# A change to a kernel

A Trainium2 kernel in raw Bass. Each change is traced through the code before it is run; then its result is given, and at the end why.

## The inputs

From the reference program:

~~~python
D_MODEL = 1024
BATCH = 1
SEQ = 256
DEPTH = 2
HEAD_DIM = 64
GROUP_WIDTH = D_MODEL // 2
GROUP_HEADS = GROUP_WIDTH // HEAD_DIM
RW_HEADS = GROUP_HEADS
RW_DIM = GROUP_WIDTH
DECAY_LORA = 64
AAA_LORA = 64
GATE_LORA = 128
RW_GN_EPS = 64e-5
MLA_HEADS = GROUP_HEADS
MLA_NOPE = HEAD_DIM
MLA_ROPE = HEAD_DIM // 2
MLA_V = HEAD_DIM
MLA_Q_RANK = D_MODEL // 4
MLA_KV_RANK = D_MODEL // 8
FOX_HEADS = GROUP_HEADS
FOX_DIM = GROUP_WIDTH
MOBA_HEADS = GROUP_HEADS
MOBA_DIM = GROUP_WIDTH
MOBA_BLOCK = 256
MOBA_TOPK = 3
MOBA_Q_CHUNK = 32
Q_BLOCK = 128
ROPE_THETA = 10000.0
NORM_EPS = 1e-6
D_FF = 256 * ((8 * D_MODEL // 3 + 255) // 256)
N_EXPERTS = 8
TOP_K = 2
D_EXPERT = 7 * D_MODEL // 2
RW_SIZES = (RW_DIM, RW_DIM, RW_DIM, DECAY_LORA, AAA_LORA, GATE_LORA)
RW_COLS = sum(RW_SIZES)
MLA_SIZES = (MLA_Q_RANK, MLA_KV_RANK, MLA_ROPE)
IN0_COLS = RW_COLS + sum(MLA_SIZES)
FOX_SIZES = (FOX_DIM, FOX_DIM, FOX_DIM, FOX_HEADS)
FOX_COLS = sum(FOX_SIZES)
D_MIX = D_MODEL
def setup_inputs(seed=0):
    out = dict(first_inputs(seed))
    for name, value in second_inputs(seed + 1).items():
        if name != "x":
            out[name + "_2"] = value
    return out
def setup_inputs(seed=0):
    import zlib
    import numpy as np
    out = dict(_drawn_inputs(seed))
    spreads = {}
    factors = {'rw_lnx_b_0': 2.743,
     'mla_qnorm_0': 2.702,
     'norm_gain_2': 4.323,
     'conv_b_2': 3.519,
     'gate_a_b_2': 35.868,
     'gate_x_b_2': 26.529}
    for name, (base, spread) in spreads.items():
        noise = np.random.default_rng([zlib.crc32(name.encode()), seed]).standard_normal(out[name].shape)
        drawn = base * np.exp(spread * noise) if base else spread * noise
        out[name] = __import__('jax').numpy.asarray(drawn.astype(out[name].dtype))
    for name, factor in factors.items():
        out[name] = (out[name] * factor).astype(out[name].dtype)
    return out
~~~

## The kernel

This version passes the check below. Parts that the changes do not touch are left out, as marked.

~~~python
from contextlib import ExitStack
import itertools
import numpy as np
import concourse.bass as bass
from concourse import mybir
F32 = mybir.dt.float32
F32R = mybir.dt.float32r
BF16 = mybir.dt.bfloat16
I32 = mybir.dt.int32
ALU = mybir.AluOpType
ACT = mybir.ActivationFunctionType
AX_X = mybir.AxisListType.X
P = 128
T = 256
# ... lines 15 to 19 left out
GW = NH * HD
GC = GW // P
E = 8
RING = 5
DEEP = 7
SLOT = 2048
SLOT_COLS = SLOT // DC
N_IN0, N_OUT, N_FFN, N_IN1 = 9, 4, 33, 12
# ... lines 28 to 32 left out
N_EARLY = N_IN0 + N_OUT + N_FFN + N_IN1 + N_OUT
N_MOE = E * MOE_SLOTS
N_IN2 = 14
N_LATE = 2 * (N_IN2 + N_OUT)
# ... lines 37 to 99 left out
PARAMS = dict(
    gains=8 * DC, mu=14, w0=GC, a0=GC, kkp=GC, kap=GC, rkp=GC, lnxg=GC, lnxb=GC,
    qnorm=2, kvnorm=1, wa2=GW, g2=GW, wuq=2 * NH * P, wukv=NH * P + GW,
    foxbf=1, wf=DC * NH, router=DC * E, convw=2 * 2 * 4, convb=4, gab=4, gxb=4, lam=4,
    gaw=2 * 2 * P, gxw=2 * 2 * P)
def program(nc, x_dram, const_dram, param_dram, w_dram, out_dram, const_at):
    ctx = ExitStack()
    with ctx:
        def sb(name, cols, dt=F32):
            return ctx.enter_context(nc.sbuf_tensor(name, [P, cols], dt))
        def sem(name):
            return ctx.enter_context(nc.semaphore(name))
        with nc.sbuf_tensor("weight_ring", [P, DEEP * SLOT], F32) as ring:
# ... lines 113 to 119 stand in the diff
        split_ring = [sb(f"split_ring{i}", SLOT, F32R) for i in range(DEEP)]
        whi = split_ring[RING:]
        with nc.sbuf_tensor("attention_qk", [P, 2 * NH * T], F32) as mla_qk:
            pass
        uhi_ = sb("operand_high", DC * T, F32R)
        ulo_ = sb("operand_low", DC * T, F32R)
        hT_ = sb("hT", DC * T)
        with nc.sbuf_tensor("moe_down_high0", [P, SLOT], F32R) as down_high0:
            pass
        with nc.sbuf_tensor("late_y_low", [P, DC * T], F32R) as ylo_:
            pass
        yc_ = sb("ycat", DC * T)
        with ExitStack() as over:
            yhi = over.enter_context(nc.sbuf_tensor("expert_out_high", [P, D], F32R))
            ylo = over.enter_context(nc.sbuf_tensor("expert_out_low", [P, D], F32R))
        with nc.sbuf_tensor("late_y_high", [P, DC * T], F32R) as yhi_:
# ... lines 136 to 142 left out
        with ExitStack() as over:
            over.enter_context(nc.sbuf_tensor("parameters_start", [P, par_at["wa2"][0]], F32))
            late_high = [over.enter_context(nc.sbuf_tensor(f"late_high{i}", [P, SLOT], F32R)) for i in range(2)]
        with ExitStack() as over:
            over.enter_context(nc.sbuf_tensor("parameters_first", [P, par_at["wa2"][0]], F32))
            pair_high1 = over.enter_context(nc.sbuf_tensor("moe_pair_high1", [P, 2 * SLOT], F32R))
# ... lines 149 to 153 left out
        ARENA = 15872
        with nc.sbuf_tensor("arena", [P, ARENA], F32) as arena:
            pass
        with ExitStack() as over:
            over.enter_context(nc.sbuf_tensor("arena_start", [P, ARENA - 4 * SLOT - 4 * 512 - T], F32))
            ohT = over.enter_context(nc.sbuf_tensor("onehot_turned", [P, T], F32R))
            hhi = [over.enter_context(nc.sbuf_tensor(f"hidden_high{i}", [P, 512], F32R)) for i in range(2)]
            hlo = [over.enter_context(nc.sbuf_tensor(f"hidden_low{i}", [P, 512], F32R)) for i in range(2)]
            pair_high0 = over.enter_context(nc.sbuf_tensor("moe_pair_high0", [P, 2 * SLOT], F32R))
            down_high1 = over.enter_context(nc.sbuf_tensor("moe_down_high1", [P, SLOT], F32R))
            down_low.append(over.enter_context(nc.sbuf_tensor("moe_down_low1", [P, SLOT], F32R)))
# ... lines 165 to 167 left out
        def high_buffer(n, late):
            if not late and n >= N_IN0:
                return (late_high[0], late_high[1], whi[1], whi[0])[(n - N_IN0) % 4]
# ... lines 171 to 176 left out
        u_parts, y_parts = (uhi, ulo), [x[:, :].rearrange("p (c t) -> p c t", c=DC) for x in (yhi_, ylo_)]
        xhi, xlo = [[x[:, i * D:(i + 1) * D].rearrange("p (c s) -> p c s", c=DC) for i in range(2)] for x in (uhi_, ulo_)]
        ycat = yc_[:, :].rearrange("p (c t) -> p c t", c=DC)
# ... lines 180 to 186 left out
        def col(name, i):
            a, _ = par_at[name]
            return par[:, a + i:a + i + 1]
# ... lines 190 to 192 left out
            def take(self, n):
                a = self.at
                self.at += n
                assert self.at <= ARENA, self.at
                return arena[:, a:a + n]
        def chunks(ap, c):
            return ap.rearrange("p (c t) -> p c t", c=c)
        banks = [ctx.enter_context(nc.psum_tensor(f"bank{i}", [P, 512], F32)) for i in range(8)]
# ... lines 201 to 208 left out
        high = [sem("weights_high_ready"), sem("late_weights_high_ready")]
# ... lines 210 to 212 left out
        names = ("std_ready", "h_ready", "y_ready",
# ... lines 214 to 216 left out
                 "gn_sq", "gn_std", "gn_inv", "kk_sq", "kk_std", "kk_inv", "mix_ready", "lerp_out", "attended", "raw_ready", "lerp_in", "std_done", "latent",
# ... lines 218 to 226 left out
                 "act_hi", "act_lo", "moe_xh", "moe_h", "moe_tr", "moe_hh", "ffn_h", "ffn_hh", "moe_act", "moe_vec", "ffn_gate", "ffn_gu", "ffn_sig", "ffn_hid", "ffn_down", "out_ready")
        S = {n: sem(n) for n in names}
# ... lines 229 to 240 left out
            def take(self, eng):
                eng.wait_ge(self.filled, self.nc + 1)
                return banks[self.which[self.nc % len(self.which)]]
            def free(self, ins):
                ins.then_inc(self.freed, 1)
                self.nc += 1
                return self.nc
        A = Channel((0, 1, 6, 7), sem("psum_for_scalar"), sem("scalar_read_psum"))
        V = Channel((2, 3, 4, 5), sem("psum_for_vector"), sem("vector_read_psum"))
        late_A = Channel((), sem("turned_for_scalar"), sem("scalar_read_turned"))
        early_out = Channel((), sem("out_for_vector"), sem("vector_read_out"))
        class Step:
            def __init__(self, eng, chain):
                self.eng, self.chain, self.n, self.said = eng, chain, 0, {}
            def own(self, ins):
                self.n += 1
                ins.then_inc(self.chain, 1)
                self.eng.wait_ge(self.chain, self.n)
            def lone(self, ins):
                self.n += 1
                ins.then_inc(self.chain, 1)
            def settle(self):
                self.eng.wait_ge(self.chain, self.n)
            def say(self, ins, name):
                self.said[name] = self.said.get(name, 0) + 1
                ins.then_inc(S[name], 1)
            def wait_said(self, name):
                self.eng.wait_ge(S[name], self.said[name])
        pieces_of = {1: 0, 2: 4, 3: 8, 6: 12, 7: 16}
        def gain_of(k, c):
            return late_gain[:, c:c + 1] if k == 5 else col("gains", k * DC + c)
# ... lines 272 to 277 left out
        vml = ar.take(TT * GW).rearrange("p (a n) -> p a n", a=TT)
        assert ar.at == NH * 512
        rw_v = chunks(ar.take(GC * T), GC)
        g_ = chunks(ar.take(GC * T), GC)
        vtok = ar.take(TT * GW).rearrange("p (a n) -> p a n", a=TT)
        head_std = ar.take(T)[0:NH]
        Sbd = ar.take(GW).rearrange("p (c n) -> p c n", c=GC)
# ... lines 285 to 293 left out
        def mixed(slot):
            if slot == 6:
                return rw_dl
            return rw_v[:, 2 * slot - 8:2 * slot - 6, :] if slot >= 4 else rw_rk[:, 2 * slot:2 * slot + 2, :]
        qh = chunks(mla_qk[:, 0:NH * T], NH)
        kh = chunks(mla_qk[:, NH * T:2 * NH * T], NH)
        qlat = chunks(yc_[:, 0:2 * T], 2)
        kvl, kpe = yc_[:, 2 * T:3 * T], yc_[:, 3 * T:4 * T]
        att_area = arena[:, ARENA - (NL + 4) * 384:ARENA]
        att = Arena(ARENA - (NL + 4) * 384)
        Lg = [att.take(384) for _ in range(NL)]
        PTs = [att.take(384) for _ in range(4)]
        before = Arena(ARENA - (NL + 4) * 384)
        shifted = [before.take(2 * (T + 1)).rearrange("p (j t) -> p j t", j=2) for _ in range(2)]
        std_q, std_kv, kpe_sin, kpe_cos = [before.take(T) for _ in range(4)]
        inv0 = before.take(T)
        raw = [before.take(2 * T) for _ in range(2)]
        assert before.at <= ARENA
        rt1, rt2 = att_area[:, 0:2 * T], att_area[:, 2 * T:4 * T]
        KR = scratch_b[:, 2048:4096].rearrange("p (c a k t) -> p c a k t", c=GC, a=TT, k=2)
        Bs = chunks(scratch_b[:, 4096:5120], GC)
        Ks = chunks(scratch_b[:, 5120:6144], GC)
# ... lines 316 to 323 stand in the diff
        E1, E2, E3 = cs, csx, logd
        kk = chunks(scratch_b[:, 0:GC * T], GC)
        AT0, AT1 = arena[:, DECAYS:DECAYS + NH * 384], arena[:, 0:NH * 384]
        AT = [x.rearrange("p (h q s) -> p h q s", h=NH, q=3) for x in (AT0, AT1)]
        BLOCK0, BLOCK1 = DECAYS + NH * 384, NH * 384
# ... lines 329 to 342 left out
        fv = a1.take(TT * GW).rearrange("p (a n) -> p a n", a=TT)
        mq = chunks(a1.take(GC * T), GC)
        mk = chunks(a1.take(GC * T), GC)
        mv = a1.take(TT * GW).rearrange("p (a n) -> p a n", a=TT)
        inv2 = a1.take(T)
        fz, fe, fl, fd, fnd = [a1.take(T) for _ in range(5)]
# ... lines 349 to 354 left out
        rank, selm, ex, comb, posm = [am.take(TT * E) for _ in range(5)]
# ... lines 356 to 362 left out
        sigb = [am.take(2 * T) for _ in range(2)]
        hf = [am.take(2 * T) for _ in range(2)]
        inv1 = am.take(T)
        xg = chunks(mla_qk[:, 0:DC * T], DC)
# ... lines 367 to 370 left out
        hv = ah.take(TT * GW).rearrange("p (a n) -> p a n", a=TT)
        gate = chunks(ah.take(DC * T), DC)
        cq, ck = [chunks(ah.take(2 * T), 2) for _ in range(2)]
# ... lines 374 to 377 left out
        lr, li, lt = [chunks(ah.take(2 * T), 2) for _ in range(3)]
        la, lu, lq = lr, li, bx
        zl, zb = [ah.take(4 * 384).rearrange("p (h n) -> p h n", h=4) for _ in range(2)]
        zw = zb
        LOGITS = ah.at
        late_Lg = [ah.take(384) for _ in range(NH)]
# ... lines 384 to 392 left out
        cos_late, sin_late = yc_[:, 0:T], yc_[:, T:2 * T]
# ... lines 394 to 400 left out
        LATE_ORDER = (8, 10, 11, 0, 1, 2, 3, 12, 4, 5, 9, 13, 6, 7) + tuple(range(N_IN2, N_IN2 + N_OUT))
# ... lines 402 to 413 left out
        def early_row(n):
            if n < N_IN0:
                return IN0_ORDER[n]
            at = N_IN0 + N_OUT + N_FFN
# ... lines 418 to 441 left out
        block = ctx.enter_context(nc.Block())
        @block.tensor
        def _(pe):
            wn = [0, 0]
# ... lines 446 to 456 left out
            operand = {"pieces": 0, "first": {}}
            def operand_split(order=range(DC), pieces=2):
                for i in range(pieces):
                    operand["first"][order[i * DC // pieces]] = operand["pieces"] + i + 1
                operand["pieces"] += pieces
            def operand_piece(c):
                if c in operand["first"]:
                    pe.wait_ge(S["act_lo"], operand["first"].pop(c))
            def project(ch, late=0, order=range(DC), x=u_parts):
                n = wn[late]
                h, l = parts(n, late, DC)
                bank = ch.claim(pe)[:, :].rearrange("p (j t) -> p j t", j=2)
                pe.wait_ge(high[late], n + 1)
                for j in range(2):
                    cols = slice(j * P, (j + 1) * P)
                    for i, c in enumerate(order):
                        operand_piece(c)
                        mm(bank[:, j, :], h[:, c, cols], x[0][:, c, :], start=(i == 0), stop=False)
                        mm(bank[:, j, :], h[:, c, cols], x[1][:, c, :], start=False, stop=False)
                    pe.wait_ge(split[late], n + 1)
                    for i, c in enumerate(order):
                        last = mm(bank[:, j, :], l[:, c, cols], x[0][:, c, :], start=False, stop=(i == DC - 1))
                consumed[late, n] = (ch.filled, ch.fill(last))
                wn[late] += 1
            def project_tok(ch, late=0):
                n = wn[late]
# ... lines 483 to 485 left out
                for a in range(TT):
                    rows = slice(a * P, (a + 1) * P)
# ... lines 488 to 495 left out
                wn[late] += 1
# ... lines 497 to 510 left out
            def project_first(ch, order=range(DC), x=u_parts, late=0):
                n = wn[late]
# ... lines 513 to 526 left out
                wn[late] += 1
# ... lines 528 to 562 left out
            operand_split(pieces=4)
# ... lines 564 to 574 left out
            project(V)
            project(V)
            project(V)
# ... lines 578 to 586 left out
            project(V)
            project(V)
            pe.wait_ge(S["kk_sq"], 1)
            head_sums([sq_[:, (GC + c) * T:(GC + c + 1) * T] for c in range(GC)])
            project(V)
# ... lines 592 to 598 left out
            project(V)
            project(V)
# ... lines 601 to 607 left out
            for a in range(TT):
                bank = A.claim(pe)
                A.fill(mm(bank[:, :], kvl[:, a * P:(a + 1) * P], wukv[:, NH * P:NH * P + GW]))
            project(V)
# ... lines 612 to 633 left out
            for a in range(TT):
                bank = A.claim(pe)
                for c in range(GC):
                    last = tr(bank[:, c * P:(c + 1) * P], rw_v[:, c, a * P:(a + 1) * P])
# ... lines 638 to 687 left out
            def heads(h):
                return slice(h * HD, (h + 1) * HD)
# ... lines 690 to 700 left out
            def solved(a, x, between):
                u = A.claim(pe, 1)
                pe.wait_ge(S[f"inverse{a}"], len(LEVELS) + 1)
                pe.wait_ge(S["solve_x_taken"], a + 1)
                for h in range(NH):
                    last = mm(u[0:HD, heads(h)], DmT[a][0:HD, h, :], Xn[0:HD, heads(h)])
                last.then_inc(S["solve_u"], 1)
                between[0]()
                pe.wait_ge(S["solve_u_taken"], a + 1)
                for h in range(NH):
                    last = mm(x[HD:P, heads(h)], ATb[a][0:HD, h, HD:P], Ut[0:HD, heads(h)], start=False)
                nx = A.fill(last)
                between[1]()
                pe.wait_ge(A.freed, nx)
                for h in range(NH):
                    last = mm(u[HD:P, heads(h)], DmT[a][HD:P, h, :], Xn[HD:P, heads(h)])
                return A.fill(last)
# ... lines 718 to 727 left out
            def outputs_ended(a, bank):
                for h in range(NH):
                    last = mm(rows_out(bank, h), Ut[:, heads(h)], AT[a][:, h, 2, :], start=False)
                return A.fill(last)
            def centred(a, y_filled):
                bank = A.claim(pe)
                pe.wait_ge(A.freed, y_filled)
                A.fill(mm(bank[:, :], C("centre"), yT[:, :, a * P:(a + 1) * P]))
# ... lines 736 to 740 left out
                pe.wait_ge(S["gn_inv"], a + 1)
                for c in range(GC):
                    last = mm(bank[:, c * P:(c + 1) * P], of_head(c), head_std[:, 0:P])
                V.fill(last)
            def out_projection(k, late=0, order=range(DC), pieces=2, x=u_parts, slots=N_OUT):
                operand_split(order, pieces)
# ... lines 747 to 753 stand in the diff
                n = first_out + i
                if bank_ahead is not None:
                    pe.wait_ge(split[0], n + 1)
                    bank = V.claim(pe, bank_ahead)[:, :]
                    mm(bank, zero16[:, :], zero16[:, 0:1].broadcast_to([P, 512]), stop=False)
                    out_banks[i] = bank.rearrange("p (j t) -> p j t", j=2)
                h, l = parts(n, 0, DC)
                cols = slice(j * P, (j + 1) * P)
                for c in cs_:
# ... lines 763 to 769 stand in the diff
                bank = A.claim(pe)
                for c in range(GC):
                    last = tr(bank[:, c * P:(c + 1) * P], src[:, c, 0:P])
                A.fill(last)
            diagonal(1)
            pairs = iter(itertools.product(range(TT), range(NH)))
            for _ in range(2):
                decayed(*next(pairs))
            for n in range(len(LEVELS)):
# ... lines 779 to 784 left out
                for _ in range(2):
                    if n < len(LEVELS) - 1 or _ == 0:
                        decayed(*next(pairs))
            x0 = right_side(0)
            joined(1)
            def state_begun():
                bank = cleared(V.claim(pe))
                for c in range(GC):
# ... lines 793 to 830 stand in the diff
                    n = k + g
                    pe.wait_ge(split[0], n + 1)
                    h, l = parts(n, 0, DC)
                    bank = banks[2 * g + step % 2]
                    if step == 0 and g == 0:
                        pe.wait_ge(A.freed, A.np)
                        mm(bank[:, :], zero16[:, :], zero16[:, 0:1].broadcast_to([P, 512]), stop=False)
                        for c in range(DC):
                            operand_piece(c)
                            for j in range(2):
                                cols = slice(j * P, (j + 1) * P)
# ... lines 842 to 850 left out
                    for j in range(2):
                        cols = slice(j * P, (j + 1) * P)
# ... lines 853 to 858 left out
            def ffn_down(n, step):
# ... lines 860 to 863 left out
                for f in range(2):
                    for c in range(DC):
                        cols = slice(c * P, (c + 1) * P)
# ... lines 867 to 870 left out
            def ffn_last_down(n, step):
# ... lines 872 to 875 left out
                for c in range(DC):
                    cols = slice(c * P, (c + 1) * P)
# ... lines 878 to 883 left out
            w0 = wn[0]
# ... lines 885 to 891 left out
            wn[0] += N_FFN
            ffn_last_down(wn[0] - 1, FFN_STEPS - 1)
            operand_split(pieces=4)
# ... lines 895 to 904 left out
            project(V)
# ... lines 906 to 912 left out
            project(V)
# ... lines 914 to 949 left out
            project(V)
# ... lines 951 to 959 left out
            project(V)
# ... lines 961 to 966 left out
            project(V)
# ... lines 968 to 977 left out
            project(V)
# ... lines 979 to 984 left out
            project(V)
# ... lines 986 to 997 left out
            first_out = wn[0]
            y_piece = operand["pieces"]
            operand["pieces"] += 4
# ... lines 1001 to 1006 left out
            def out_part(i, cs_):
                h, l = parts(first_out + i, 0, DC)
                for c in cs_:
                    pe.wait_ge(S["act_lo"], y_piece + {0: 1, 1: 1, 2: 1, 3: 1, 4: 2, 5: 2, 6: 3, 7: 4}[c])
                    for j in range(2):
                        cols = slice(j * P, (j + 1) * P)
                        last = mm3(out_banks[i][:, j, :], (h[:, c, cols], l[:, c, cols]), (y_parts[0][:, c, :], y_parts[1][:, c, :]),
                                   False, c == DC - 1)
                return last
# ... lines 1016 to 1019 left out
            out_part(0, range(0, 4))
# ... lines 1021 to 1025 left out
            out_part(1, range(0, 4))
# ... lines 1027 to 1031 left out
            out_part(0, (4, 5))
            out_part(1, (4, 5))
# ... lines 1034 to 1086 left out
            with pe.Fori(0, passes) as ps:
# ... lines 1088 to 1109 left out
                def down(q):
# ... lines 1111 to 1115 left out
                    _, low_, high_ = moe_place("down", q)
                    h, l = [x.rearrange("p (f n) -> p f n", f=2) for x in (high_, low_)]
                    halves = [(f, slice(f * P, (f + 1) * P), banks[4 + o], slice(o * 512, (o + 1) * 512))
# ... lines 1119 to 1181 left out
            for l in range(2):
# ... lines 1183 to 1237 left out
                project(A, 1)
                evacuated(1)
                rope(hq, GC, "part")
                project(A, 1)
# ... lines 1242 to 1258 left out
                project(V, 1)
# ... lines 1260 to 1264 left out
                project(V, 1)
# ... lines 1266 to 1277 left out
                project(V, 1)
# ... lines 1279 to 1282 left out
                project(V, 1)
                weighted(4, third)
                weighted(6, fourth)
                out_projection(2 + l, 1, (4, 5, 6, 7, 0, 1, 2, 3), 4, y_parts)
# ... lines 1287 to 1289 left out
        def _(act):
            st = Step(act, sem("scalar_step"))
            def a_(out, in_, f, **kw):
                return act.activation(out, in_, f, **kw)
            def evac(dst, width=512):
                bank = A.take(act)
                A.free(a_(dst, bank[:, 0:width], ACT.Copy))
            def hi(n, late=0):
                lands, k = (late_landed if late else landed), place(n, late)
                turn = sum(place(i, late) == k for i in range(n + 1))
                act.wait_ge(lands[k], 16 * turn)
                before = n - (2 if n < N_IN0 and not late else 4)
                if before >= 0 and (late or not N_IN0 <= n < N_IN0 + N_OUT):
                    act.wait_ge(*consumed[late, before])
                a_(high_buffer(n, late)[:, :], raw_slot(k), ACT.Copy).then_inc(high[late], 1)
            def h_parts(k, n):
                if k in pieces_of:
                    act.wait_ge(S["h_piece"], pieces_of[k] + n + 1)
                for c in (2 * n, 2 * n + 1):
                    ins = a_(uhi[:, c, :], hT[:, c, :], ACT.Copy, scale=gain_of(k, c))
                    if c % 2:
                        st.say(ins, "act_hi")
# ... lines 1312 to 1317 left out
            def h_std(dst, bias=None):
                bank = A.take(act)
                A.free(a_(dst, bank[:, 0:T], ACT.Sqrt, scale=1.0 / D, bias=epscol if bias is None else bias))
# ... lines 1321 to 1326 left out
            def attention(n0, between=None):
                done["attention", n0] = A.nc
                for i in range(NH + LAG):
# ... lines 1330 to 1338 left out
                    if between is not None:
                        between(i)
            st.lone(a_(tiny[:, 153:154], zcol, ACT.Copy))
# ... lines 1342 to 1350 left out
            def lerped(slot, turn):
# ... lines 1352 to 1354 left out
                for j in range(2):
                    c, x = 2 * slot + j, raw[turn % 2][:, j * T:(j + 1) * T]
                    st.lone(a_(mixed(slot)[:, j, :], x, ACT.Copy, scale=stay[:, c:c + 1]))
                    ins = a_(shifted[turn % 2][:, j, 1:T + 1], x, ACT.Copy, scale=col("mu", c))
# ... lines 1359 to 1364 left out
            st.say(a_(lx[HD:P], rw_dl[HD:P, 0, :], ACT.Copy), "lora_in")
# ... lines 1366 to 1368 left out
            for dst, bias in ((logd, "w0"), (iclr, "a0"), (g_, None)):
                for j2 in range(2):
                    bank = A.take(act)
                    for j in range(2):
                        c = 2 * j2 + j
                        if bias:
                            ins = a_(dst[:, c, :], bank[:, j * T:(j + 1) * T], ACT.Sigmoid, bias=col(bias, c))
                        else:
                            ins = a_(dst[:, c, :], bank[:, j * T:(j + 1) * T], ACT.Copy)
# ... lines 1378 to 1386 left out
            for c in range(GC):
                ins = a_(sq_[:, (GC + c) * T:(GC + c + 1) * T], k_[:, c, :], ACT.Square, scale=col("kkp", c))
# ... lines 1389 to 1414 left out
            st.settle()
# ... lines 1416 to 1431 left out
            n = N_IN0
            def centred(a):
                ts_ = slice(a * P, (a + 1) * P)
                bank = A.take(act)
                b3 = bank[:, :].rearrange("p (c t) -> p c t", c=GC)
                st.say(a_(gn_sq[:, a * 512:(a + 1) * 512], bank[:, :], ACT.Square), "gn_sq")
                A.free(a_(yT[:, :, ts_], b3, ACT.Copy))
                done["gn", a] = A.nc
            def group_std():
                bank = A.take(act)
# ... lines 1442 to 1451 stand in the diff
                done["decayed", a, h] = A.nc
            def carried(a):
                for k in range(2):
                    evac(Gm[a][:, 4 * k:4 * k + 4, :], 256)
            def solve_in(a):
                act.wait_ge(S["solve_x"], a + 1)
                x, u = [banks[A.which[(A.nc + i) % 4]] for i in range(2)]
                st.say(a_(Xn[0:HD], x[0:HD, :], ACT.Copy, scale=-1.0), "solve_x_taken")
                act.wait_ge(S["solve_u"], a + 1)
                st.say(a_(Ut[0:HD], u[0:HD, :], ACT.Copy), "solve_u_taken")
                x = A.take(act)
                A.free(a_(Xn[HD:P], x[HD:P, :], ACT.Copy, scale=-1.0))
                u = A.take(act)
                A.free(a_(Ut[HD:P], u[HD:P, :], ACT.Copy))
            def outputs(a):
                bank = A.take(act)
                A.free(a_(yT[:, :, a * P:(a + 1) * P], bank[:, :].rearrange("p (c t) -> p c t", c=GC), ACT.Copy))
                done["y", a] = A.nc
            pairs = iter(itertools.product(range(TT), range(NH)))
            for _ in range(2):
                from_decayed(*next(pairs))
            for k in range(len(LEVELS)):
                carried(0)
                from_decayed(*next(pairs))
                carried(1)
# ... lines 1477 to 1500 stand in the diff
            st.say(a_(inv1, banks[3][:, 0:T], ACT.Sqrt, scale=1.0 / D, bias=epscol), "std_done")
            w0 = N_IN0 + N_OUT
            for i in range(1, FFN_STEPS):
                hi(w0 + 3 * i)
                act.wait_ge(S["ffn_scaled"], i)
# ... lines 1506 to 1522 left out
            st.lone(a_(inv_col[:, 0:1], bank[:, 0:1], ACT.Copy))
            ins = a_(inv_col[:, 1:2], bank[:, P:P + 1], ACT.Copy)
# ... lines 1525 to 1530 left out
            def tokens(dst, n):
                bank = both(A.take(act)[:, :])
                for a in range(TT):
                    ins = a_(dst[:, a, n * T:(n + 1) * T], bank[:, a, :], ACT.Copy, scale=inv_col[:, a:a + 1])
# ... lines 1535 to 1538 left out
            def y_hi1(c0, c1, n):
                act.wait_ge(S["attended"], n)
                st.say(a_(yhi_[:, c0 * T:c1 * T], yc_[:, c0 * T:c1 * T], ACT.Copy), "act_hi")
# ... lines 1542 to 1547 left out
            def taken_turned(n, ch=A):
                done["turned", NH + n] = ch.nc
                bank = ch.take(act)
                ch.free(a_(PTs[n % 4], bank[:, 0:384], ACT.Copy))
# ... lines 1552 to 1601 left out
            for n in range(4):
                h_squares(3, n, squares_low)
                for c in (2 * n, 2 * n + 1):
                    ins = a_(xg[:, c, :], hT[:, c, :], ACT.Copy, scale=col("gains", 3 * DC + c))
# ... lines 1606 to 1613 left out
            for a in range(TT):
                for c4 in range(2):
                    bank = A.take(act)
                    A.free(a_(ttok[:, a, c4 * 512:(c4 + 1) * 512], bank[:, :], ACT.Copy, scale=inv_col[:, a:a + 1]))
# ... lines 1618 to 1621 left out
            with act.Fori(0, passes) as ps:
                ex0, steps0 = act.snap(ps * E), act.snap(ps * QN)
                turns0 = {n: act.snap(ps * (16 * n)) for n in sorted({moe_landing(*x)[2] for x in moe_order})}
                def moe_hi(kind, q):
                    landing, n, each = moe_landing(kind, q)
                    raw_, _, high_ = moe_place(kind, q)
# ... lines 1628 to 1636 left out
                    a_(high_, raw_, ACT.Copy).then_inc(moe_high_ready, 1)
                def gathered(e):
                    act.wait_ge(S["moe_g"], ex0 + (e + 1))
                    for o in range(2):
                        at = (e % 2) * D + o * 512
                        a_(uhi_[:, at:at + 512], banks[6 + o][:, :], ACT.Copy).then_inc(S["moe_xh"], 1)
                def hidden_high(q):
                    act.wait_ge(S["moe_tr"], steps0 + (q + 1))
                    a_(hhi[q % 2][:, 0:T], banks[3][:, 0:T], ACT.Copy).then_inc(S["moe_hh"], 1)
                def expert_out(e):
                    act.wait_ge(S["moe_down"], steps0 + (QN + (e + 1) * MOE_STEPS))
                    for o in range(2):
                        a_(yhi[:, o * 512:(o + 1) * 512], banks[4 + o][:, :], ACT.Copy, scale=gslot[:, 0:1]).then_inc(S["moe_yhi"], 1)
# ... lines 1650 to 1654 left out
                for q in range(QN):
# ... lines 1656 to 1670 left out
                    if j == 6:
                        act.wait_ge(S["moe_gt"], ex0 + (e + 1))
                        a_(gslot[:, 0:1], banks[2][:, T:T + 1], ACT.Copy).then_inc(S["moe_act"], 1)
                        a_(ohT[:, :], banks[2][:, 0:T], ACT.Copy).then_inc(S["moe_ohT"], 1)
# ... lines 1675 to 1694 left out
            for l in range(2):
                wl = l * (N_IN2 + N_OUT)
                n0 = (3 + l) * NH
                def taken(dst):
                    bank = A.take(act)
                    A.free(a_(dst, bank[:, :], ACT.Copy))
                def taken_tok(dst):
                    bank = A.take(act)[:, :].rearrange("p (a n) -> p a n", a=TT)
                    st.lone(a_(dst[:, 0, :], bank[:, 0, :], ACT.Copy, scale=inv_col[:, 0:1]))
                    A.free(a_(dst[:, 1, :], bank[:, 1, :], ACT.Copy, scale=inv_col[:, 1:2]))
# ... lines 1705 to 1710 left out
                def piece(c):
                    cols = slice(c * T, (c + 2) * T)
                    act.wait_ge(S["y_piece"], st.said.get("late_hi", 0) + 1)
# ... lines 1714 to 1812 left out
        def _(dve):
            st = Step(dve, sem("vector_step"))
            tt, ts, stt, cp = dve.tensor_tensor, dve.tensor_scalar, dve.scalar_tensor_tensor, dve.tensor_copy
# ... lines 1816 to 1823 left out
            def lo(n, late=0):
                dve.wait_ge(high[late], n + 1)
                k = place(n, late)
                high_ = high_buffer(n, late)
                tt(split_ring[k][:, :], raw_slot(k), high_[:, :].bitcast(F32), ALU.subtract).then_inc(split[late], 1)
# ... lines 1829 to 1861 left out
            def x_lo(k, n):
                dve.wait_ge(S["act_hi"], st.said.get("act_lo", 0) + 1)
                for c in (2 * n, 2 * n + 1):
                    ins = stt(ulo[:, c, :], hT[:, c, :], gain_of(k, c), uhi[:, c, :].bitcast(F32), ALU.mult, ALU.subtract)
                    if c % 2:
                        st.say(ins, "act_lo")
# ... lines 1868 to 1882 left out
            def late_decay_start():
                dve.wait_ge(tables_loaded, 32)
                st.own(ts(L(2), lam, -1.0, None, ALU.mult))
                st.say(tt(L(0), L(2), lam, ALU.max), "lam_in")
                st.own(ts(L(6), lam, 0.0, None, ALU.min))
# ... lines 1888 to 1890 left out
                st.say(ts(late_root, late_root, EPS, None, ALU.add), "late_gain")
            def late_decay():
                dve.wait_ge(S["lam_e"], 1)
                st.own(ts(L(3), L(1), 2.0, None, ALU.add))
                st.own(dve.reciprocal(L(3), L(3)))
                st.own(tt(L(3), L(3), L(1), ALU.mult))
                st.own(tt(L(4), L(3), L(3), ALU.mult))
                st.own(ts(L(5), L(4), 1.0 / 17, 1.0 / 15, ALU.mult, ALU.add))
                for k in (13, 11, 9, 7, 5, 3, 1):
                    st.own(tt(L(5), L(5), L(4), ALU.mult))
                    st.own(ts(L(5), L(5), 1.0 / k, None, ALU.add))
                st.own(tt(L(5), L(5), L(3), ALU.mult))
                st.own(stt(L(6), L(5), -2.0, L(6), ALU.mult, ALU.add))
                st.own(ts(lam_s, L(6), 8.0, None, ALU.mult))
            dve.wait_ge(x_landed, 16)
            for n in range(4):
                cols = slice(2 * n * T, (2 * n + 2) * T)
# ... lines 1908 to 1915 left out
            st.lone(ts(omka, Pm("kap"), -1.0, 1.0, ALU.mult, ALU.add))
            st.lone(ts(stay, Pm("mu"), -1.0, 1.0, ALU.mult, ALU.add))
            st.settle()
# ... lines 1919 to 1944 left out
            st.own(ts(logd, logd, -float(np.exp(-0.5)), None, ALU.mult))
# ... lines 1946 to 1949 left out
            st.settle()
# ... lines 1951 to 1953 left out
            st.own(tt(cs8, cs8, mid.rearrange("p (n o) -> p n o", o=1).broadcast_to([P, 8, P]), ALU.subtract))
            st.lone(tt(csx, cs, logd, ALU.subtract))
# ... lines 1956 to 1961 left out
            scaled(both(yc_[:, 2 * T:4 * T]), inv0)
# ... lines 1963 to 1966 left out
            st.own(ts(head_std[:, 0:T], head_std[:, 0:T], 1e-12, None, ALU.max))
# ... lines 1968 to 1974 left out
            st.lone(stt(qlat[:, 0, :], qlat[:, 0, :], col("qnorm", 0), std_q, ALU.mult, ALU.mult))
            st.lone(stt(qlat[:, 1, :], qlat[:, 1, :], col("qnorm", 1), std_q, ALU.mult, ALU.mult))
            st.say(stt(kvl, kvl, col("kvnorm", 0), std_kv, ALU.mult, ALU.mult), "mla_kv")
# ... lines 1978 to 1988 left out
            for c in range(GC):
                st.lone(ts(bon[:, c, :], iclr[:, c, :], col("kap", c), omka[:, c:c + 1], ALU.mult, ALU.add))
            st.settle()
            st.own(tt(k2, k_, bon, ALU.mult))
            for c in range(GC):
                ins = stt(bon[:, c, :], r_[:, c, :], col("rkp", c), k2[:, c, :], ALU.mult, ALU.mult)
# ... lines 1995 to 2000 left out
            dve.wait_ge(*consumed[0, N_IN0 - 2])
            for j2 in range(2):
                bank = V.take(dve)
                for j in range(2):
                    c = 2 * j2 + j
                    ins = stt(kk[:, c, :], k_[:, c, :], col("kkp", c), bank[:, j * T:(j + 1) * T], ALU.mult, ALU.mult)
# ... lines 2007 to 2025 left out
            def keys(i):
                if i in (0, 2):
# ... lines 2028 to 2030 left out
                    v2 = rw_v[:, i:i + 2, :]
# ... lines 2032 to 2046 left out
            st.say(dve.memset(tiny[:, 162:163], 0.0), "attended")
# ... lines 2048 to 2050 left out
            def diagonal(a):
                for par_ in range(2):
                    bank = V.take(dve)
                    V.free(tt(ATb[a][:, slice(par_, NH, 2), :], bank[:, :].rearrange("p (h s) -> p h s", h=4), per_head("diagonal", 4), ALU.mult))
# ... lines 2055 to 2061 left out
                                               bank[:, 0:T].rearrange("p (h s) -> p h s", h=4)))
                dve.wait_ge(V.freed, V.nc)
                if n + 1 < len(LEVELS):
                    st.say(dve.transpose(flat_D[a], flat_DT[a]), f"inverse{a}")
                else:
                    st.say(dve.memset(tiny[:, 136:137], 0.0), f"inverse{a}")
# ... lines 2068 to 2087 stand in the diff
            diagonal(0)
            diagonal(1)
            for n in range(len(LEVELS)):
# ... lines 2091 to 2100 stand in the diff
                if c == GC - 1:
                    V.free(ins)
                else:
                    st.lone(ins)
# ... lines 2105 to 2123 stand in the diff
            x_lo(1, 0)
            lo(N_IN0 + 5)
            add_out(2)
            x_lo(1, 1)
            add_out(3)
            x_lo(1, 2)
            x_lo(1, 3)
            lo(N_IN0 + N_OUT + 2)
            wf = Pm("wf").rearrange("p (c n) -> p c n", c=DC)
            for c in range(DC):
                st.lone(ts(wf[:, c, :], wf[:, c, :], col("gains", 2 * DC + c), None, ALU.mult))
            st.settle()
# ... lines 2136 to 2142 left out
            def ffn_step(s, n):
# ... lines 2144 to 2149 left out
                tt(hlo[s][:, :], hf[s], hhi[s][:, :].bitcast(F32), ALU.subtract).then_inc(S["ffn_hid"], 1)
            w0 = N_IN0 + N_OUT
# ... lines 2152 to 2184 left out
            st.own(ts(z8, z8, par[0:NH, par_at["foxbf"][0]:par_at["foxbf"][0] + 1], None, ALU.add))
            st.own(ts(fe[0:NH], z8, -1.0, None, ALU.mult))
            st.say(tt(fl[0:NH], fe[0:NH], z8, ALU.max), "fox_z")
            st.own(ts(z8, z8, 0.0, None, ALU.min))
# ... lines 2189 to 2191 left out
            st.own(tt(z8, z8, fe[0:NH], ALU.subtract))
            st.own(ts(fl[0:NH], z8, 0.0, 1.0, ALU.mult, ALU.add))
            st.own(dve.tensor_tensor_scan(fd[0:NH], fl[0:NH], z8, 0.0, ALU.mult, ALU.add))
            st.say(ts(fnd[0:NH], fd[0:NH], -1.0, None, ALU.mult), "fox_d")
            lo(w1 + 5)
            scaled(fq[:, 2:4, :], inv2)
            def y_lo1(c0, c1):
                dve.wait_ge(S["act_hi"], st.said["act_lo"] + 1)
                st.say(tt(ylo_[:, c0 * T:c1 * T], yc_[:, c0 * T:c1 * T], yhi_[:, c0 * T:c1 * T].bitcast(F32), ALU.subtract), "act_lo")
            def attended():
                dve.wait_ge(V.freed, V.nc)
                st.say(dve.memset(tiny[:, 155:156], 0.0), "attended")
# ... lines 2204 to 2215 left out
            def weighted(n):
                bank = V.take(dve)
                V.free(cp(ycat[:, n // 2, :], bank[:, 0:T]))
# ... lines 2219 to 2253 left out
            attended()
# ... lines 2255 to 2270 left out
            attended()
# ... lines 2272 to 2283 left out
            attended()
            y_lo1(6, 7)
            weighted(14)
            attended()
            y_lo1(7, 8)
            for n in range(N_OUT):
# ... lines 2290 to 2294 left out
            st.lone(ts(lg[:, 0:E], bank[:, 0:E], inv_col[:, 0:1], None, ALU.mult))
            V.free(ts(lg[:, E:2 * E], bank[:, E:2 * E], inv_col[:, 1:2], None, ALU.mult))
            dve.wait_ge(V.freed, V.nc)
            st.settle()
# ... lines 2299 to 2301 left out
            st.say(tt(ex.rearrange("p (a e) -> p a e", a=TT), l3, m3(m0), ALU.subtract), "router_l")
# ... lines 2303 to 2314 left out
            st.say(ts(selm, rank, 1.5, None, ALU.is_lt), "router_sel")
# ... lines 2316 to 2325 left out
            st.settle()
# ... lines 2327 to 2340 left out
            with dve.Fori(0, passes) as ps:
                ex0, steps0, slots0 = dve.snap(ps * E), dve.snap(ps * QN), dve.snap(ps * N_MOE)
                adds0 = dve.snap(ps * (4 * E))
                def choose(e):
# ... lines 2345 to 2348 left out
                    ts(oh[:, 0, :], C("slot_iota"), cur[:, 0:1], None, ALU.is_equal).then_inc(S["moe_vec"], 1)
                    ts(oh[:, 1, :], C("slot_iota"), cur[:, 1:2], None, ALU.is_equal).then_inc(S["onehot"], 1)
                def moe_lo(kind, q):
                    raw_, low_, high_ = moe_place(kind, q)
                    dve.wait_ge(moe_high_ready, slots0 + (moe_at[kind, q] + 1))
                    tt(low_, raw_, high_.bitcast(F32), ALU.subtract).then_inc(moe_split, 1)
# ... lines 2355 to 2363 left out
                def hidden_low(q):
                    dve.wait_ge(S["moe_hh"], steps0 + (q + 1))
                    tt(hlo[q % 2][:, 0:T], banks[3][:, 0:T], hhi[q % 2][:, 0:T].bitcast(F32), ALU.subtract).then_inc(S["moe_hid"], 1)
# ... lines 2367 to 2419 left out
            for l in range(2):
# ... lines 2421 to 2433 left out
                def piece(c):
                    cols = slice(c * T, (c + 2) * T)
                    dve.wait_ge(S["act_hi"], st.said["act_lo"] + 1)
# ... lines 2437 to 2568 left out
        def _(pool):
# ... lines 2570 to 2598 left out
        def _(sp):
# ... lines 2600 to 2639 left out
            for x in moe_order[:FIRST]:
                landing, _, each = moe_landing(*x)
# ... lines 2642 to 2731 left out
~~~

## The check

Each version is built for the chip and then run in the instruction-level simulator with its race detector on. The run must end, and the outputs must be finite and agree with the reference within bounds. A version can fail by a data race, a semaphore race, a deadlock, NaN or inf, wrong values, a read of memory that it has not written, or a refusal by the build. The simulator fills memory that was never written with NaN and refuses most reads of bytes that still belong to an earlier tile.

## Change 1, to the kernel above

~~~diff
--- before.py
+++ after.py
@@ -113,7 +113,7 @@
             pass
         with ExitStack() as over:
             over.enter_context(nc.sbuf_tensor("ring_start", [P, 3 * SLOT], F32))
-            scratch_b = over.enter_context(nc.sbuf_tensor("rwkv_scratch", [P, 7168], F32))
+            scratch_b = over.enter_context(nc.sbuf_tensor("rwkv_scratch", [P, 6144], F32))
         with ExitStack() as over:
             pair_low = [over.enter_context(nc.sbuf_tensor(f"moe_pair_low{i}", [P, 2 * SLOT], F32R)) for i in range(PAIRS)]
             down_low = [over.enter_context(nc.sbuf_tensor("moe_down_low0", [P, SLOT], F32R))]
@@ -316,8 +316,8 @@
         Btok = mla_qk[:, 0:GW]
         Ktok = mla_qk[:, GW:2 * GW]
         gn_sq = arena[:, DECAYS:DECAYS + 2 * GW]
-        Xn = scratch_b[:, 6144:6656]
-        Ut = scratch_b[:, 6656:7168]
+        Xn = mla_qk[:, 2 * GW:3 * GW]
+        Ut = mla_qk[:, 3 * GW:4 * GW]
         yT = ycat[:, 0:GC, :]
         k2 = chunks(sq_[:, 0:GC * T], GC)
         bon = chunks(sq_[:, GC * T:2 * GC * T], GC)
@@ -747,7 +747,7 @@
                 for _ in range(slots):
                     project(V, late, order, x)
             attended = operand["pieces"] + 1
-            operand["pieces"] += 3
+            operand["pieces"] += 4
             first_out = wn[0]
             out_banks = {}
             def out_part(i, j, cs_, bank_ahead=None):
@@ -763,7 +763,6 @@
                     last = mm3(out_banks[i][:, j, :], (h[:, c, cols], l[:, c, cols]), (y_parts[0][:, c, :], y_parts[1][:, c, :]),
                                False, c == GC - 1)
                 return last
-            of_rwkv = range(GC)
             pe.wait_ge(S["keys_ready"], 1)
             diagonal(0)
             for src in (Bs, Ks):
@@ -793,38 +792,45 @@
                     mm(bank[:, c * P:(c + 1) * P], Ktok[:, c * P:(c + 1) * P], vtok[:, 0, c * P:(c + 1) * P], start=False, stop=False)
                 state.append(bank)
             state = []
-            u0 = solved(0, x0, (state_begun, lambda: None))
+            both_pairs, first_pair, second_pair = (4, 5, 6, 7), (4, 5), (6, 7)
+            pe.wait_ge(S["act_lo"], attended)
+            u0 = solved(0, x0, (state_begun, lambda: out_part(0, 0, first_pair, 3)))
             y0 = outputs_begun(0)
             pe.wait_ge(A.freed, u0)
             for c in range(GC):
                 last = mm(state[0][:, c * P:(c + 1) * P], Btok[:, c * P:(c + 1) * P], Ut[:, c * P:(c + 1) * P], start=False)
             V.fill(last)
             y_filled = outputs_ended(0, y0)
+            out_part(0, 0, second_pair)
             centred(0, y_filled)
             x1 = right_side(1)
-            pe.wait_ge(S["act_lo"], attended)
-            u1 = solved(1, x1, (lambda: out_part(0, 0, (4, 5), 2), lambda: out_part(0, 0, (6, 7))))
+            u1 = solved(1, x1, (lambda: out_part(0, 1, first_pair), lambda: out_part(0, 1, second_pair)))
             group_sums(0)
             y1 = outputs_begun(1)
+            out_part(1, 0, first_pair, 3)
             pe.wait_ge(A.freed, u1)
             y_filled = outputs_ended(1, y1)
-            out_part(0, 1, (4, 5))
             spread(0)
             centred(1, y_filled)
-            out_part(0, 1, (6, 7))
-            out_part(1, 0, (4, 5), 2)
+            out_part(1, 0, second_pair)
             group_sums(1)
-            out_part(1, 0, (6, 7))
-            out_part(1, 1, (4, 5, 6, 7))
+            out_part(1, 1, both_pairs)
+            out_part(2, 0, first_pair, 3)
             spread(1)
+            out_part(2, 0, second_pair)
+            out_part(2, 1, both_pairs)
+            out_part(3, 0, both_pairs, 3)
+            out_part(3, 1, both_pairs)
             pe.wait_ge(S["act_lo"], attended + 2)
             for i in range(2):
                 for j in range(2):
-                    last = out_part(i, j, of_rwkv)
+                    out_part(i, j, (0, 1))
+            pe.wait_ge(S["act_lo"], attended + 3)
+            for i in range(N_OUT):
+                for j in range(2):
+                    last = out_part(i, j, (2, 3) if i < 2 else range(GC))
                 consumed[0, first_out + i] = (V.filled, V.fill(last))
-            wn[0] += 2
-            for _ in range(N_OUT - 2):
-                project(V, 0, x=y_parts)
+            wn[0] += N_OUT
             operand_split(pieces=4)
             def ffn_gu(k, step):
                 for g in range(2):
@@ -1442,10 +1448,10 @@
                 A.free(a_(head_std[:, 0:P], bank[0:NH, 0:P], ACT.Sqrt, scale=1.0 / HD, bias=tiny[0:NH, 131:132]))
                 done["gn_std", A.nc] = A.nc
                 return A.nc
-            def y_hi(a):
+            def y_hi(a, n, cs_):
                 ts_ = slice(a * P, (a + 1) * P)
-                act.wait_ge(S["y_ready"], a + 1)
-                st.say(a_(y_parts[0][:, 0:GC, ts_], ycat[:, 0:GC, ts_], ACT.Copy), "act_hi")
+                act.wait_ge(S["y_ready"], n)
+                st.say(a_(y_parts[0][:, cs_, ts_], ycat[:, cs_, ts_], ACT.Copy), "act_hi")
             def from_decayed(a, h):
                 bank = A.take(act)
                 A.free(a_(AT[a][:, h].rearrange("p q s -> p (q s)"), bank[:, 0:384], ACT.Copy))
@@ -1477,24 +1483,26 @@
                 for _ in range(2):
                     if k < len(LEVELS) - 1 or _ == 0:
                         from_decayed(*next(pairs))
-                if k in (1, 2):
-                    hi(n + k - 1)
+                if k in (1, 2, 4):
+                    hi(n + min(k - 1, 2))
                 if k == 3:
                     act.wait_ge(S["attended"], 1)
                     st.say(a_(yhi_[:, GC * T:], yc_[:, GC * T:], ACT.Copy), "act_hi")
             solve_in(0)
+            hi(n + 3)
             outputs(0)
             centred(0)
             solve_in(1)
             done["gn_std", 0] = group_std()
             outputs(1)
             centred(1)
-            y_hi(0)
+            y_hi(0, 1, slice(0, GC))
             done["gn_std", 1] = group_std()
-            hi(n + 2)
-            y_hi(1)
+            y_hi(1, 2, slice(0, 2))
+            y_hi(1, 3, slice(2, GC))
             for n in range(4):
-                hi(N_IN0 + 3 + n)
+                if n:
+                    hi(N_IN0 + 3 + n)
                 h_parts(1, n)
                 h_squares(1, n, squares_low)
             act.wait_ge(S["std_ready"], 1)
@@ -2068,20 +2076,25 @@
             def group_inverse(a):
                 dve.wait_ge(A.freed, done["gn_std", a])
                 st.say(dve.reciprocal(head_std[:, 0:P], head_std[:, 0:P]), "gn_inv")
-            def group_norm(a):
+            def group_scaled(a):
                 ts_ = slice(a * P, (a + 1) * P)
                 dve.wait_ge(A.freed, done["gn", a])
-                bank = V.take(dve)
-                V.free(tt(yT[:, :, ts_], yT[:, :, ts_], bank[:, :].rearrange("p (c t) -> p c t", c=GC), ALU.mult))
-                dve.wait_ge(V.freed, V.nc)
-                for c in range(GC):
-                    st.lone(stt(yT[:, c, ts_], yT[:, c, ts_], col("lnxg", c), rw_v[:, c, ts_], ALU.mult, ALU.add))
-                st.settle()
-                st.say(tt(ycat[:, 0:GC, ts_], yT[:, :, ts_], g_[:, :, ts_], ALU.mult), "y_ready")
-            def y_lo(a):
+                st.own(tt(yT[:, :, ts_], yT[:, :, ts_], g_[:, :, ts_], ALU.mult))
+            def group_norm(a, pieces):
+                ts_ = slice(a * P, (a + 1) * P)
+                bank = V.take(dve)[:, :].rearrange("p (c t) -> p c t", c=GC)
+                for cs_ in pieces:
+                    ins = tt(yT[:, cs_, ts_], yT[:, cs_, ts_], bank[:, cs_, :], ALU.mult)
+                    if cs_ is pieces[-1]:
+                        V.free(ins)
+                        dve.wait_ge(V.freed, V.nc)
+                    else:
+                        st.own(ins)
+                    st.say(tt(ycat[:, cs_, ts_], yT[:, cs_, ts_], rw_v[:, cs_, ts_], ALU.add), "y_ready")
+            def y_lo(a, cs_):
                 ts_ = slice(a * P, (a + 1) * P)
                 dve.wait_ge(S["act_hi"], st.said["act_lo"] + 1)
-                st.say(tt(y_parts[1][:, 0:GC, ts_], ycat[:, 0:GC, ts_], y_parts[0][:, 0:GC, ts_].bitcast(F32), ALU.subtract), "act_lo")
+                st.say(tt(y_parts[1][:, cs_, ts_], ycat[:, cs_, ts_], y_parts[0][:, cs_, ts_].bitcast(F32), ALU.subtract), "act_lo")
             for a in range(TT):
                 st.lone(cp(DmT[a], per_head("eye", NH)))
             st.settle()
@@ -2091,10 +2104,15 @@
                 if n:
                     joined(1, n - 1)
                 joined(0, n)
+                if n in (2, 3):
+                    lo(N_IN0 + n - 2)
+                if n == 4:
+                    dve.wait_ge(S["act_hi"], st.said["act_lo"] + 1)
+                    st.say(tt(ylo_[:, GC * T:], yc_[:, GC * T:], yhi_[:, GC * T:].bitcast(F32), ALU.subtract), "act_lo")
             joined(1, len(LEVELS) - 1)
-            dve.wait_ge(S["act_hi"], st.said["act_lo"] + 1)
-            st.say(tt(ylo_[:, GC * T:], yc_[:, GC * T:], yhi_[:, GC * T:].bitcast(F32), ALU.subtract), "act_lo")
-            lo(N_IN0)
+            lo(N_IN0 + 2)
+            for c in range(GC):
+                st.lone(stt(rw_v[:, c, :], rw_v[:, c, :], col("lnxb", c), g_[:, c, :], ALU.add, ALU.mult))
             bank = V.take(dve)
             for c in range(GC):
                 ins = stt(Sbd[:, c, :], bank[:, c * P:(c + 1) * P], fend[:, c:c + 1], C("same_head"), ALU.mult, ALU.mult)
@@ -2105,19 +2123,21 @@
             st.settle()
             dve.wait_ge(V.freed, V.nc)
             st.say(dve.memset(tiny[:, 139:140], 0.0), "state_ready")
-            lo(N_IN0 + 1)
             for c in range(GC):
-                st.lone(ts(rw_v[:, c, :], rw_v[:, c, :], col("lnxb", c), None, ALU.add))
+                st.lone(ts(g_[:, c, :], g_[:, c, :], col("lnxg", c), None, ALU.mult))
             st.settle()
+            lo(N_IN0 + 3)
+            late_decay()
+            every, halves = slice(0, GC), (slice(0, 2), slice(2, GC))
+            group_scaled(0)
             group_inverse(0)
-            group_norm(0)
-            late_decay()
-            y_lo(0)
+            group_norm(0, (every,))
+            group_scaled(1)
+            y_lo(0, every)
             group_inverse(1)
-            group_norm(1)
-            y_lo(1)
-            lo(N_IN0 + 2)
-            lo(N_IN0 + 3)
+            group_norm(1, halves)
+            y_lo(1, halves[0])
+            y_lo(1, halves[1])
             add_out(0)
             lo(N_IN0 + 4)
             add_out(1)
~~~

### Trace

1. The hunks, in order.
- H1: `rwkv_scratch` shrinks from 7168 to 6144 columns.
- H2: `Xn`, `Ut` move to `mla_qk[:, 2*GW:3*GW]` and `[3*GW:4*GW]`.
- H3: PE reserves 4 `act_lo` pieces instead of 3.
- H4: `of_rwkv` removed.
- H5: PE reorders `out_part`; all four out slots now claim V banks with `bank_ahead` 3; the two `project(V, 0, x=y_parts)` calls go.
- H6: `y_hi` takes a wait value and a chunk slice.
- H7: ACT moves `hi(n+2)` into level k=4 and `hi(n+3)` after `solve_in(0)`; three `y_hi` calls.
- H8: DVE splits `group_norm` into `group_scaled` and `group_norm`; algebra refolded.
- H9: `lo(N_IN0)`, `lo(N_IN0+1)` and the `ylo_` write move into the level loop; `rw_v` is updated by `stt` with `st.lone`.
- H10: `g_` scaled in place by `lnxg`; new call order.

2. H1, H2: GW = 512 and `mla_qk` has 2·8·256 = 4096 columns. `Btok` is 0:512, `Ktok` 512:1024, `Xn` 1024:1536, `Ut` 1536:2048. No overlap among them. The highest remaining printed use of `scratch_b` is `Ks` at 5120:6144, inside the new size. `Xn`/`Ut` now lie over `qh` heads 4 to 7. Is attention finished reading `qh` before ACT writes `Xn`? ACT passes `act.wait_ge(S["attended"], 1)` at k == 3, before `solve_in(0)`, and DVE says "attended" at the end of its keys/attention block. `solve_in` writes and `solved` reads `Xn`, `Ut` under the same names and waits as before. The wait on "attended" closes it.

3. H3, counts of `act_lo` and `act_hi`. DVE says: attention low (attended), `y_lo(0)` (+1), `y_lo(1, halves[0])` (+2), `y_lo(1, halves[1])` (+3): four pieces, matching `+= 4`. ACT says `act_hi` four times in the same order. PE waits `attended + 2` before chunks (0,1), which both token halves have then written, and `attended + 3` before chunks 2,3. `y_ready`: `group_norm(0, (every,))` says 1, `group_norm(1, halves)` says 2 and 3; `y_hi` waits 1, 2, 3. The counts agree.

4. H5, V banks (2,3,4,5). Let the state fill be number s, `np` = s at the state claim. `claim` is left out; `ahead` is read as `np + ahead`.
- `out_part(0,0,first_pair,3)` inside `solved(0)`: np = s, index s+3.
- State fill: np = s+1. `out_part(1,0,…,3)` before `spread(0)`: index s+4, the state bank, usable after DVE frees s.
- `spread(0)` fills s+1: np = s+2. `out_part(2,…,3)`: s+5, the bank of spread(0), usable after `group_norm(0)` frees it.
- `spread(1)` fills s+2: np = s+3. `out_part(3,…,3)`: s+6, the bank of spread(1).
The final loop fills i = 0..3 as s+3..s+6. The indices match. In the passing code the claims were s+1+2 = s+3 and s+2+2 = s+4, consistent with this reading.

5. Cycles on those claims? s+3 shares a bank with s−1, freed in `joined(1, last)`, which needs nothing later from PE. s+5 needs `group_norm(0)`: it needs `spread(0)`, `group_inverse(0)` and `group_scaled(0)`, all fed by earlier PE work. s+6 needs `group_norm(1)`, which needs `spread(1)`, already issued; before it DVE runs `y_lo(0)`, needing `y_hi(0)`, which ACT issues after `centred(1)`, filled earlier by PE. No cycle here.

6. Accumulation. Each claimed bank is zeroed by the 512-column `zero16` matmul; later `mm3` calls pass start False. Chunks per (i,j): (0,0) gets 4,5 / 6,7 / 0,1 / 2,3; (0,1) the same; (1,0) 4,5 / 6,7 / 0,1 / 2,3; (1,1) 4–7 / 0,1 / 2,3; slots 2 and 3 get 4–7 then `range(GC)`. Every chunk once, c = 3 last.

7. H7, H9, weight slots n = 9..12. High buffers are `late_high[0]`, `late_high[1]`, `whi[1]`, `whi[0]`; the `consumed` wait is skipped for 9..12 as before. `hi(9)` at k=1, `hi(10)` at k=2, `hi(11)` at k=4, `hi(12)` after `solve_in(0)`; then `hi(13..15)`. Order stays ascending. The passing code's `if k == 3` shows at least four levels; the length of `LEVELS` is left out, and 8 = 2·TT·NH/2 pairs give a count: 16 pairs = 2 + 3·(L−1) + 2, so L = 5 and k = 4 exists. `lo(9)` at n=2 needs `hi(9)` after ACT level 1; `lo(10)` at n=3; `lo(11)` after the loop needs `hi(11)` after ACT level 4, which depends only on level work DVE has already done. `lo(12)` follows `state_ready` and needs `hi(12)`, after `solve_in(0)`, whose PE side waits on `split[0] >= 10` and `act_lo >= attended`, both produced in the DVE loop. `hi(12)` waits for the landing of weight 12; the SP issue waits are left out. `whi[1]`, `whi[0]` last held slots 7, 8, consumed by `project(V)` long before PE's level work that ACT waits on. The PE wait on `attended` is met at n == 4, after ACT's k == 3. No deadlock shows.

8. Algebra. Old: ((y·inv)·lnxg + rw_v + lnxb)·g. New: `rw_v` = (rw_v + lnxb)·g, `g_` = g·lnxg, y·g_·inv + rw_v. Equal up to rounding, provided `rw_v` is formed before `g_` is scaled.

9. Is that ordered? The `rw_v` `stt` lines are `st.lone`; `st.settle()` before `state_ready` waits for the chain, and the `g_` scaling follows it. A second `st.settle()` precedes `group_scaled(0)`. Closed.

10. `rw_v` update moved ahead of `V.take` of the state bank. Who last touches `rw_v`? PE transposes it for `vtok` well before the levels, and DVE's `keys` writes it before "attended". DVE has since taken V banks filled later by PE (`diagonal`, `joined`), and the Trainium skill, "TensorE: Matmul & The Clock Gate", states that matmuls complete in program order. DVE's own `keys` writes: lines 2032 to 2046 are left out; `st.settle()` after the `DmT` copies precedes the update and covers the chain. `g_` was written by ACT before bank reads DVE later depends on. Ordered.

11. `group_scaled(a)` writes `yT` after `A.freed >= done["gn", a]`, the completion of ACT's copy into `yT`; PE's read in `centred` preceded that fill. `st.own` orders it before `group_norm`. Inside `group_norm(1)`: piece 0 `tt` is `own`, then the add says `y_ready`; piece 1 touches chunks 2:4 only, waits `V.freed`, then adds. `cs_ is pieces[-1]` holds by identity. `group_scaled(1)` writes tokens 128:256 while ACT's `y_hi(0)` reads 0:128. `group_inverse(1)` overwrites `head_std` after `gn_std` 1, as before. Operands: one PSUM input per `tt`, pointer scalars from SBUF, all from partition 0. `late_decay()` moves earlier by one `group_norm`; it waits on `lam_e`, whose producer is left out.

12. `attended` half of `y_parts` is now read by PE in `solved(0)`; `pe.wait_ge(S["act_lo"], attended)` precedes it. Closed.

13. Weighing. Counts, bank indices and chunk coverage all agree, and no wait cycle shows in the printed lines. The riskiest new accesses are `Xn`/`Ut` over `qh`, closed by `act.wait_ge(S["attended"], 1)`, and the reuse of the spread banks by slots 2 and 3, closed by the claim against `V.freed`. Residual risk lies in the left-out `claim` and SP issue waits. The forecast is a pass.

Verdict before the run: it passes the check (chance of passing: 70 in 100).

### Result

The version passed the check. It also gave the right result on a Trainium2 chip.

## Why change 1 passed

A near version failed with a data race:

~~~text
RaceCondition: Single-core race (core 0)
WRITE(rwkv_scratch) without proper synchronization with prior op WRITE(split_ring6) which is Activation instruction #151, but this WRITE is only synchronized with Activation instructions through #147.
Prior Instruction I-13051 : ACT Activation wait:S[weights_landed2]>=48 out=[dt.float32r@split_ring6_set:[[2048, 128], [1, 2048]]] in=[dt.float32@weight_ring_set+4096:[[14336, 128], [1, 2048]], 0, 1, 0] func=ActivationFunctionType.Copy  update:S[weights_high_ready]++1
[cut]
~~~

From that version to this one:

~~~diff
--- before.py
+++ after.py
@@ -114,5 +114,5 @@
         with ExitStack() as over:
             over.enter_context(nc.sbuf_tensor("ring_start", [P, 3 * SLOT], F32))
-            scratch_b = over.enter_context(nc.sbuf_tensor("rwkv_scratch", [P, 7168], F32))
+            scratch_b = over.enter_context(nc.sbuf_tensor("rwkv_scratch", [P, 6144], F32))
         with ExitStack() as over:
             pair_low = [over.enter_context(nc.sbuf_tensor(f"moe_pair_low{i}", [P, 2 * SLOT], F32R)) for i in range(PAIRS)]
@@ -317,6 +317,6 @@
         Ktok = mla_qk[:, GW:2 * GW]
         gn_sq = arena[:, DECAYS:DECAYS + 2 * GW]
-        Xn = scratch_b[:, 6144:6656]
-        Ut = scratch_b[:, 6656:7168]
+        Xn = mla_qk[:, 2 * GW:3 * GW]
+        Ut = mla_qk[:, 3 * GW:4 * GW]
         yT = ycat[:, 0:GC, :]
         k2 = chunks(sq_[:, 0:GC * T], GC)
~~~

The most fragile place is the overlay of `rwkv_scratch` on the weight ring. It starts after `ring_start` at 3·2048 = 6144 columns. At 7168 wide it ends at 13312 and covers the first 1024 columns of `split_ring6`, which spans 12288 to 14336. `whi = split_ring[RING:]` makes `split_ring6` equal to `whi[1]`, and `high_buffer` gives `whi[1]` to slot `N_IN0 + 2`. The old `Xn` (6144:6656) and `Ut` (6656:7168) lay exactly in that overlap.

In the passing kernel `hi(n + 2)` came after both `solve_in` calls. The change moves it into level k = 4, ahead of `solve_in(0)`, so the high half is live while the solves write `Xn` and `Ut`. The near version kept the old placement. Its message names a write to `rwkv_scratch` unordered with I-13051, the ACT copy into `split_ring6`. The message is cut before the later instruction; the only printed views of the scratch in those bytes are `Xn` and `Ut`, written in `solve_in`, and `solve_in(0)` comes next after `hi(n + 2)`. The rule comes from the code and the message: overlaid buffers share bytes, so a second write needs ordering after the first and must not land while the first is still to be read.

Width 6144 ends the scratch at 12288, where `split_ring6` begins. `Xn` and `Ut` move to `mla_qk` columns 1024 to 2048, over `qh` heads 4 to 7, behind `act.wait_ge(S["attended"], 1)`.

The trace in hindsight. Step 2 checked the new place: it put `Xn` and `Ut` over `qh` heads 4 to 7, closed by the wait on "attended". No step linked the scratch overlay to `whi[1]`, the reason the first two hunks accompany the earlier `hi(n + 2)`. Step 7's "8 = 2·TT·NH/2 pairs" is false: 2·2·8/2 is 16, and its L = 5 from 2 + 3·4 + 2 = 16 holds. Step 7 is also wrong that `whi[0]` last held a weight slot: `whi[0]` is `split_ring5`, ring columns 10240 to 12288, the bytes of `Bs` and `Ks` (scratch 4096:6144). The earlier `hi(n + 3)` overwrites them, and no step checked its order against their last reads. Step 4 rested on a guessed reading of `claim`. Steps 7, 10 and 11 rested on left-out lines (SP issue, `keys`, the producer of `lam_e`). The pass, with the chip run, settles those doubts.

To carry over. When a change moves a write into a ring slot earlier, add up the column ranges of every buffer overlaid on that ring and check which scratch views share bytes with the slot while it is live.
